# A change to a kernel

A Trainium2 kernel in raw Bass. Each change is traced through the code before it is run; then its result is given, and at the end why.

## The inputs

From the reference program:

~~~python
D_MODEL = 1024
BATCH = 1
SEQ = 256
DEPTH = 1
CHUNK = 64
N_MEM = 256
SB_HEADS = 8
SB_HEAD_DIM = 64
SB_WIDTH = SB_HEADS * SB_HEAD_DIM
SB_BLOCK = 128
CONV_CH = 256
CONV_WIDTH = 31
SSM_CH = 256
SSM_GROUP = 16
SSM_GROUPS = SSM_CH // SSM_GROUP
SSM_STATE = 64
MIX_WIDTH = SB_WIDTH + CONV_CH + SSM_CH
IN_PROJ = 3 * SB_WIDTH + 2 * CONV_CH + SSM_CH
XA_HEADS = 4
XA_HEAD_DIM = D_MODEL // XA_HEADS
XA_WIDTH = XA_HEADS * XA_HEAD_DIM
FFN_HIDDEN = ((int(math.ceil(8 * D_MODEL / 3)) + 255) // 256) * 256
EPS = 1e-6
CTX_LEN = 256
GRID_W = 64
ML_WIDTH = D_MODEL // 2
ML_HEADS = 4
ML_HEAD_DIM = ML_WIDTH // ML_HEADS
ML_CHUNK = 128
GLA_WIDTH = D_MODEL - ML_WIDTH
GLA_HEADS = 4
GLA_DV = GLA_WIDTH // GLA_HEADS
GLA_KEY_WIDTH = GLA_WIDTH // 2
GLA_DK = GLA_KEY_WIDTH // GLA_HEADS
GLA_RANK = 16
GLA_TAU = 16.0
GLA_CHUNK = 64
CONV_W = 3
MIX_WIDTH_2 = ML_WIDTH + GLA_WIDTH
P_TOTAL = sum(PROJ_WIDTHS)
PEER_HEADS = 8
PEER_NKEYS = 128
PEER_TOPK = 16
PEER_QDIM = 256
def setup_inputs(seed=0):
    out = dict(first_inputs(seed))
    for name, value in second_inputs(seed + 1).items():
        if name != "x":
            out[name + "_2"] = value
    return out
def setup_inputs(seed=0):
    import zlib
    import numpy as np
    out = dict(_drawn_inputs(seed))
    spreads = {}
    factors = {'norm_mix_g': 3.025,
     'sb_q_norm_g': 8.0,
     'sb_k_norm_g': 8.0,
     'conv_dw_b': 2.975,
     'conv_ln_g': 5.95,
     'conv_ln_b': 6.282,
     'ssm_lam_re': 8.0,
     'ssm_b_re': 2.695,
     'ssm_c_re': 2.701,
     'branch_norm_g': 3.648,
     'norm_xa_g': 8.0,
     'norm_mem_g': 8.0,
     'xa_q_norm_g': 8.0,
     'xa_k_norm_g': 8.0,
     'norm_ffn_g': 4.634,
     'ctx_2': 2.835,
     'b_mod_2': 4.27,
     'norm1_g_2': 8.0,
     'ml_norm_g_2': 200.0,
     'gla_lr_w2_2': 2.88,
     'gla_alpha_b_2': 21.824,
     'gla_norm_g_2': 41.558,
     'norm2_g_2': 64.0,
     'norm_f_g_2': 24.328,
     'c_ctx_2': 2.979,
     'ml_conv_w_2': 8.0}
    for name, (base, spread) in spreads.items():
        noise = np.random.default_rng([zlib.crc32(name.encode()), seed]).standard_normal(out[name].shape)
        drawn = base * np.exp(spread * noise) if base else spread * noise
        out[name] = jnp.asarray(drawn.astype(out[name].dtype))
    for name, factor in factors.items():
        out[name] = (out[name] * factor).astype(out[name].dtype)
    return out
~~~

## The kernel

This version passes the check below. Parts that the changes do not touch are left out, as marked.

~~~python
from contextlib import ExitStack
import math
import concourse.bass as bass
from concourse import mybir
ALU = mybir.AluOpType
ACT = mybir.ActivationFunctionType
AX = mybir.AxisListType
F32 = mybir.dt.float32
F32R = mybir.dt.float32r
U32 = mybir.dt.uint32
I32 = mybir.dt.int32
P = 128
D = 1024
KD = D // P
T = 256
# ... lines 16 to 54 left out
        self.number, self.bank, self.takers, self.rank = {}, {}, {}, {}
# ... lines 56 to 58 left out
    def add(self, key, takers, banked=True, upper=0):
# ... lines 60 to 63 left out
        before = None
# ... lines 65 to 90 left out
    return slice(P, T) if (direction, block) == (0, 3) else slice(0, P) if (direction, block) == (1, 2) else slice(0, T)
def program(nc, d):
    plan = Products()
    items, released = [], []
    halves_, halves_released = [], []
    first_items, first_made = [], []
    with ExitStack() as ctx:
        def sb(name, shape, dt=F32):
            t = ctx.enter_context(nc.sbuf_tensor(name, shape, dt))
            return t[tuple(slice(0, n) for n in shape)]
        def sem(name):
            return ctx.enter_context(nc.semaphore(name))
        x = sb("x", [P, KD, T])
        par = sb("par", [P, NPAR])
        ones = sb("ones", [P, P])
        eps = sb("eps", [P, 1])
        eps2 = sb("eps2", [P, 1])
        pick = sb("pick", [P, 8])
        mod = sb("mod", [P, 6, KD, 2])
        gain = sb("gain", [P, 3, KD])
        assert COLS["norm2_g"][0] + 6 == T and COLS["normf_g"][0] >= T
        acts = [par[:, 0:T], sb("acts", [P, T])]
        kept_acts = nc.dram_tensor("kept_acts", (NE, P, T), F32, kind="Internal").ap()
        shapes = {"ring": [P, RING, SLOT], "hh": [P, 2, KD, T], "tables": [P, 2, P], "idx": [P, 3, T]}
        big_parts = {"head": [P, KD * T + 2 * 512 + KD * 32], "hid_low": [P, FB, T], "gates": [P, 4, T],
                     "hid_high": [P, FB, T], "ffn_h": [P, 2, KD, T], "ffn_w": [P, 2, 3, SLOT]}
        big_parts["tail"] = [P, NE * T - sum(math.prod(shape[1:]) for shape in big_parts.values())]
        def views(prefix, dt, shapes):
            with ExitStack() as place:
                handles = {n: place.enter_context(nc.sbuf_tensor(prefix + n, shape, dt)) for n, shape in shapes.items()}
            return {n: t[tuple(slice(0, w) for w in shapes[n])] for n, t in handles.items()}
        whole = views("", F32, {"big": [P, NE * T], **shapes})
        split = views("split_", F32R, {**big_parts, **shapes})
        big, ring = whole["big"], whole["ring"]
        places, at = {}, 0
        for place in sorted(FIRST_HIGH + (XO_LOW, XO_HIGH, MIXED)):
# ... lines 127 to 132 stand in the diff
        ident, iota = tables[:, 0], tables[:, 1]
        idx = whole["idx"]
        ps = ctx.enter_context(nc.psum_tensor("ps", [P, 8, 512], F32))
        sums = ps[:, 4:8, :].rearrange("p b (h t) -> p (b h) t", t=T)
        def col(name, i=0, parts=P):
            at, n = COLS[name]
            assert i < n
            return par[0:parts, at + i:at + i + 1]
        def cols(name):
            at, n = COLS[name]
            return par[:, at:at + n]
        area = Area(big, NE * T)
        sq = area.take(KD, T)
        std = area.take(2, 512)
        weight_sums = std.rearrange("p h (d t) -> p h d t", d=2)
        cond = area.take(KD, 32)
        first = area.at
        lower = area.take(P)
        pair1 = area.take(P)
        qk = area.take(8, T)
        v_sb = area.take(TB, 512)
        u = area.take(2, T)
        glu_e = area.take(2, T)
        pad = area.take(2, CW - 1 + T)
        conv = area.take(2, T)
        cvo = area.take(2, T)
        ssb = area.take(4, NS, 16)
        sm = area.take(24, NS)
        bb = area.take(2, 2, 4, 32)
        bb_t = area.take(2, 2, P)
        bbt = area.take(2, NS, 16)
        cc = area.take(3, NS, 32)
        ramp = area.take(T)
        area.take(-area.at % 16)
        trig_at = area.at
        trig = area.take(2, NS, T)
        bu = area.take(2, NS, T)
        rot = area.take(2, NS, T)
        rot2 = area.take(NS, T)
        ys = area.take(2, T)
        g_e = area.take(2, T)
# ... lines 174 to 194 left out
        hid_low, hid_high = split["hid_low"], split["hid_high"]
        fh_high, fh_low = (split["ffn_h"][:, i] for i in range(2))
        fw_high, fw_low = (split["ffn_w"][:, i] for i in range(2))
# ... lines 198 to 207 left out
        lat_high, lat_low = split["head"][:, 0:KD * T].rearrange("p (k t) -> p k t", k=KD), split["hh"][:, 1]
        ctx_high, ctx_low = split["ring"][:, RING - 1, :].rearrange("p (k t) -> p k t", k=KD), split["hh"][:, 0]
# ... lines 210 to 225 left out
        rows2 = area.take(2, T)[0:36]
# ... lines 227 to 233 left out
        g_rows = area.take(6, 512)[0:36]
# ... lines 235 to 255 left out
        query_in = split["hid_high"].rearrange("p j t -> p (j t)")
# ... lines 257 to 263 left out
        split_slots = split["ring"].rearrange("p s (n w) -> p (s n) w", n=2)
# ... lines 265 to 267 left out
        h_high, h_low = split["hh"][:, 0], split["hh"][:, 1]
# ... lines 269 to 271 left out
        memory_high, memory_low = split["hh"][:, 1], split["hh"][:, 0]
        mixed_high, mixed_low = rounded_at(FIRST_HIGH[4]), rounded_at(MIXED)
        query_sq = big[:, QUERY_SQ:QUERY_SQ + KD * T].rearrange("p (k t) -> p k t", k=KD)
        xq_high, xq_low = split["hh"][:, 1], split["hh"][:, 0]
# ... lines 276 to 280 left out
        std_f = idx[:, 0, :]
        h_std = idx[:, 1, :]
# ... lines 283 to 287 left out
        made = sem("product_made")
# ... lines 289 to 291 left out
        def flag(name):
            if name not in flags:
                flags[name] = sem(name)
            return flags[name]
# ... lines 296 to 303 left out
        def first_tiles(n):
            at = first_items[n]
            high = first_high[n % 3 if n < 14 else 3 + (n - 14) % 3]
            return at, ring[:, at % RING, :], high, split["ring"][:, at % RING, :]
# ... lines 308 to 314 left out
            def link(self, ins):
                self.n += 1
                ins.then_inc(chain[self.name], 1)
                self.eng.wait_ge(chain[self.name], self.n)
# ... lines 319 to 328 left out
            def wait(self, name, n=1):
                self.eng.wait_ge(flag(name), n)
        block = ctx.enter_context(nc.Block())
        @block.tensor
        def _(pe):
# ... lines 334 to 374 left out
            def mm(out, lhsT, rhs, start=True, stop=True):
                return nc.tensor.matmul(out, lhsT, rhs, start=start, stop=stop, skip_group_check=True)
# ... lines 377 to 485 left out
            for i in range(4):
                last = nc.tensor.transpose(bank[:, i * P:(i + 1) * P],
                                           bb[:, i // 2, i % 2, :, :].rearrange("p c h -> p (c h)"), ident[:, :])
# ... lines 489 to 564 left out
            for i in (0, 2, 1, 3):
                bank = begin(("qk_r", i), "dve")
                for j in range(2):
                    for n in range(2):
                        row = 32 * ((2 * i + j) % 4) + 16 * n
                        last = mm(bank[64 * n:64 * n + 64, j * T:(j + 1) * T], ident[:, row:row + 1].to_broadcast([P, 64]),
# ... lines 571 to 613 left out
            def inverses_of_heads(name, at):
                pe.wait_ge(flag(name + "_inverse"), 1)
                for i in range(2):
                    bank = begin((name + "_r", i), "dve")
                    for j in range(2):
                        row = 32 * (2 * i + j)
                        last = mm(bank[:, j * T:(j + 1) * T], ident[:, row:row + 1].to_broadcast([P, P]), std[:, at, 0:T])
# ... lines 621 to 696 left out
            def turn_probs(hd):
                pe.wait_ge(flag("xa_probs_ready"), hd + 1)
                bank = begin(("xpt", hd), "act")
                for m in range(2):
                    for b in range(TB):
                        at = m * T + b * P
                        last = nc.tensor.transpose(bank[:, at:at + P], xp[:, hd % 2, b, m * P:(m + 1) * P], ident[:, :])
# ... lines 704 to 791 left out
                        bank = begin((name, m), "act", upper=upper)
                        three(bank[:, 0:T], w, ctx_high, ctx_low, True)
                    three(bank[:, T:], w, lat_high, lat_low, False).then_inc(made, 1)
                    release_half(w)
            def project_lat(name, i, upper=0):
                bank = begin((name, i), "act", upper=upper)
                ws = [next_half("w2_" + name, i, m) for m in range(2)]
                for m in range(2):
                    last = three(bank[:, m * T:(m + 1) * T], ws[m], lat_high, lat_low, m == 0)
                last.then_inc(made, 1)
                release_half(*ws)
            keys_of("mk", MH)
            for i in range(2):
                project_lat("mq", i)
            after("gates", "act")
            pe.wait_ge(flag("lr_loaded"), 16)
            for i in range(4):
                bank = begin(("alpha", i), "dve")
                mm(bank, lr_w[:, i // 2, (i % 2) * P:(i % 2) * P + P], glr).then_inc(made, 1)
            def values_of(name, b, ws, upper=0):
                bank = begin((name, b), "act", upper=upper)
                high, low = (ctx_high, ctx_low) if b < 2 else (lat_high, lat_low)
                at = slice(b % 2 * P, b % 2 * P + P)
                for k in range(KD):
                    if k % 2 == 0:
                        w_high_, w_low_ = half_split(ws[k // 2], 2)
                    mm(bank, high[:, k, at], w_high_[:, k % 2, :], k == 0, False)
                    mm(bank, high[:, k, at], w_low_[:, k % 2, :], False, False)
                    last = mm(bank, low[:, k, at], w_high_[:, k % 2, :], False, k == KD - 1)
                last.then_inc(made, 1)
            wv = [next_half("w2_mv", i // 2, i % 2) for i in range(4)]
            for b in range(4):
                values_of("mv", b, wv)
            release_half(*wv)
            pe.wait_ge(flag("gate_rows_ready"), 1)
            bank = begin("gcol", "act")
# ... lines 828 to 842 stand in the diff
                        at = (2 * seg + b) * P
                        last = mm(bank[:, b * T:(b + 1) * T], mk_t[:, hd, at:at + P], mq_t[:, hd, :])
                    last.then_inc(made, 1)
            def values(hd):
                for dr in range(2):
                    if dr == 0:
                        pe.wait_ge(flag("scores_ready"), hd + 1)
                    else:
                        after(("ms", hd, 1))
                    bank = begin(("mn", hd, dr), "dve")
                    parts = [(0, 0), (1, 0), (2, 0), (3, P)] if dr == 0 else [(0, 0), (1, 0), (3, 0), (2, 0)]
                    for half in range(2):
                        if half:
                            pe.wait_ge(flag("weights_summed"), 2 * hd + dr + 1)
                            last = mm(bank[:, T:], ones, weight_sums[:, hd % 2, dr, :])
                            continue
                        for n, (b, lo) in enumerate(parts):
                            hi = P if (dr == 1 and b == 2) else T
                            mm(bank[:, lo:hi], mv[:, b, hd * P:(hd + 1) * P], dec[:, hd % 2, dr, b, lo:hi], n == 0, n == 3)
                    last.then_inc(made, 1)
            def gla_keys():
                pe.wait_ge(flag("gla_ready"), 1)
                for i in range(4):
                    bank = begin(("kd", i), "act", upper=1)
                    for b in range(4):
                        last = nc.tensor.transpose(bank[:, b * P:(b + 1) * P], la[:, i, b * P:(b + 1) * P], ident[:, :])
                    last.then_inc(made, 1)
            def gla_scores():
                pe.wait_ge(flag("gla_ready"), 2)
                for j in range(2):
                    bank = begin(("att", j), "act", upper=1)
                    rows_ = slice(64 * j, 64 * j + 64)
                    for c in range(4):
                        for dr in range(2):
                            for hp in range(2):
                                i = 2 * dr + hp
# ... lines 879 to 960 left out
            for i in range(PH):
# ... lines 962 to 986 left out
                if i == 1:
                    after("peer_sum")
                    bank = begin("peer_tokens", "dve")
                    for b in range(TB):
                        last = mm(bank[:, b:b + 1], query_std[:, b * P:(b + 1) * P], ident[:, 0:1])
# ... lines 992 to 1005 left out
            def turn_keys(b):
# ... lines 1007 to 1009 left out
                for i in range(3):
                    last = nc.tensor.transpose(ps[:, 4 + b, i * P:(i + 1) * P], keys3[:, i, b].rearrange("p h k -> p (h k)"),
                                               ident[:, :])
# ... lines 1013 to 1048 left out
            def turn_sums(tb):
                for k in range(KD):
                    if k % 4 == 0:
                        after(("expert_sum", tb, k // 4))
                    last = nc.tensor.transpose(turned[:, tb, k, :], token_sums[:, tb, k * P:(k + 1) * P], ident[:, :])
# ... lines 1054 to 1193 left out
        def _(dve):
# ... lines 1195 to 1199 left out
            def rounded_off(out, f, tmp):
                link(v.tensor_scalar(tmp, f, MAGIC, None, ALU.add))
                link(v.tensor_scalar(tmp, tmp, MAGIC, None, ALU.subtract))
                link(v.tensor_tensor(out, f, tmp, ALU.subtract))
# ... lines 1204 to 1214 left out
            link(v.tensor_scalar(s_k, s_k, MAGIC, None, ALU.subtract))
# ... lines 1216 to 1233 left out
            link(v.tensor_scalar(s_ar, s_ar, 1.0, None, ALU.subtract))
# ... lines 1235 to 1244 left out
            link(v.tensor_tensor(s_fi, s_fi, s_t, ALU.subtract))
# ... lines 1246 to 1252 left out
            link(v.tensor_tensor(bbt[:, 0], bbt[:, 0], bbt[:, 1], ALU.subtract))
# ... lines 1254 to 1276 left out
            for i in range(2):
                v.tensor_tensor(trig[:, i], trig[:, i], rot[:, i], ALU.subtract).then_inc(flag("turns_ready"), 1)
# ... lines 1279 to 1304 left out
            link(v.tensor_tensor(rot[:, 1], rot[:, 1], rot2, ALU.subtract))
# ... lines 1306 to 1311 left out
            for c in range(NS):
                for i in range(2):
                    last = v.tensor_tensor_scan(rot[:, i, c, :], s_mag[:, c:c + 1].to_broadcast([P, T]), rot[:, i, c, :],
# ... lines 1315 to 1318 left out
            link(v.tensor_tensor(bu[:, 0], bu[:, 0], rot2, ALU.subtract))
# ... lines 1320 to 1359 left out
            def exponents(hd):
# ... lines 1361 to 1363 left out
                s.took(("later", hd), v.tensor_tensor(z_w[:, hd % 4, :], z_s[:, hd % 4, :], bank[:, 0:384],
                                                           ALU.subtract))
                s.after(("later", hd))
            def first_low(*ns):
                for n in ns:
                    _, raw_, high, low = first_tiles(n)
                    s.wait("weights_rounded", n + 1)
                    v.tensor_tensor(low, raw_, high.bitcast(F32), ALU.subtract).then_inc(flag("weights_split"), 1)
# ... lines 1372 to 1377 left out
            v.tensor_tensor(memory_low, other, memory_high.bitcast(F32), ALU.subtract).then_inc(flag("memory_split"), 1)
# ... lines 1379 to 1425 left out
            v.tensor_tensor(mixed_low, mixed, mixed_high.bitcast(F32), ALU.subtract).then_inc(flag("mixed_split"), 1)
# ... lines 1427 to 1435 left out
            for k in range(KD):
                s.wait("h_xa", k + 1)
                v.scalar_tensor_tensor(xq_low[:, k, :], x[:, k, :], col("xa_g", k), xq_high[:, k, :].bitcast(F32),
                                       ALU.mult, ALU.subtract).then_inc(flag("h_xa_low"), 1)
# ... lines 1440 to 1453 left out
            def outputs(hd):
# ... lines 1455 to 1457 left out
                s.took(("xo", hd), v.tensor_tensor(xo_low[:, two, :], bank.rearrange("p (a t) -> p a t", a=2),
                                                   xo_high[:, two, :].bitcast(F32), ALU.subtract))
# ... lines 1460 to 1470 left out
            def ffn_low(n):
                q = n % 3
                s.wait("weights_rounded", len(first_items) + n + 1)
                v.tensor_tensor(fw_low[:, q, :], ring[:, (ffn_at + n) % RING, :], fw_high[:, q, :].bitcast(F32),
                                ALU.subtract).then_inc(flag("weights_split"), 1)
# ... lines 1476 to 1494 left out
            v.tensor_tensor(fh_low, h, fh_high.bitcast(F32), ALU.subtract).then_inc(flag("ffn_h_split"), 1)
# ... lines 1496 to 1504 left out
            for i, (scale, which, g_) in enumerate(((1, 0, "norm1_g"), (1, 1, "norm1_g"), (4, 0, "norm2_g"))):
                v.scalar_tensor_tensor(gain[:, i, :], mod[:, scale, :, which], 1.0, cols(g_), ALU.add, ALU.mult)\
                    .then_inc(flag("gain_ready"), 1)
            s.wait("gain_ready", 3)
            def hidden_low(j):
                s.wait("hid_high_ready", j + 1)
                v.tensor_tensor(hid_low[:, j, :], hid[:, j, :], hid_high[:, j, :].bitcast(F32), ALU.subtract)\
# ... lines 1512 to 1526 left out
            def half_low(*ns):
                for n in ns:
                    raw_, high, low = half_tiles(n)
                    s.wait("halves_high", n + 1)
                    v.tensor_tensor(low, raw_, high.bitcast(F32), ALU.subtract).then_inc(flag("halves_split"), 1)
            s.wait("ctx_high_ready")
            v.tensor_tensor(ctx_low, other, ctx_high.bitcast(F32), ALU.subtract).then_inc(flag("ctx_split"), 1)
# ... lines 1534 to 1545 left out
            def lat_remainder(k):
                s.wait("lat_high_ready", k + 1)
                v.scalar_tensor_tensor(lat_low[:, k, :], h[:, k, :], mod[:, 0, k, 0:1], lat_high[:, k, :].bitcast(F32),
                                       ALU.add, ALU.subtract).then_inc(flag("lat_split"), 1)
# ... lines 1550 to 1554 left out
            f_raw, f_log, f_sum, gd, run = (g_rows[:, i] for i in (1, 2, 5, 3, 4))
# ... lines 1556 to 1563 left out
            one = lambda r: ones[r, 0:1].to_broadcast([r.stop - r.start, T])
            def running(dst, src, r, part, backwards, op, initial, by):
                lo, hi = part
                a, b = dst[r, lo:hi], src[r, lo:hi]
                if backwards:
                    a, b = a[:, ::-1], b[:, ::-1]
                return v.tensor_tensor_scan(a, one(r) if by is None else b, b, initial, *op)
            add_, max_ = (ALU.mult, ALU.add), (ALU.max, ALU.max)
            ctx_, lat_ = (0, T), (T, 2 * T)
            running(f_sum, f_raw, fwd, ctx_, True, add_, 0.0, None)
            running(f_sum, f_raw, fwd, lat_, False, add_, 0.0, None)
            running(f_sum, f_raw, bwd, ctx_, False, add_, 0.0, None)
            link(running(f_sum, f_raw, bwd, lat_, True, add_, 0.0, None))
            s.after("gates", "act")
            i_gate = g_rows[:, 0]
            link(v.tensor_tensor(gd[:, 0:T], i_gate[:, 0:T], f_raw[:, 0:T], ALU.subtract))
            link(v.tensor_tensor(gd[:, 0:T], gd[:, 0:T], f_sum[:, 0:T], ALU.add))
            v.tensor_tensor(gd[:, T:], i_gate[:, T:], f_sum[:, T:], ALU.subtract).then_inc(flag("gate_rows_ready"), 1)
            s.wait("gate_rows_ready")
            link(v.tensor_reduce(run[:, 0:1], gd[:, 0:T], AX.X, ALU.max))
            running(run, gd, fwd, lat_, False, max_, run[fwd, 0:1], 1)
            link(running(run, gd, bwd, lat_, True, max_, run[bwd, 0:1], 1))
            m_row = run[:, T:]
            link(v.tensor_tensor(m_row, m_row, f_sum[:, T:], ALU.add))
            link(v.tensor_scalar(m_row, m_row, 0.0, None, ALU.max))
            v.tensor_tensor(rows2[:, 0], f_sum[:, T:], m_row, ALU.subtract).then_inc(flag("m_rows_ready"), 1)
            def short_conv(dst, src, c):
                w0, w1, w2 = (col("conv_w", 8 * j + c) for j in range(3))
                link(v.tensor_scalar(dst, src, w1, None, ALU.mult))
                spans = []
                if dst.shape[1] == 2 * T:
                    spans.append((dst[:, 1:T], src[:, 0:T - 1], dst[:, 0:T - 1], src[:, 1:T]))
                    dst, src = dst[:, T:2 * T], src[:, T:2 * T]
                d4, s4 = (t.rearrange("p (r n) -> p r n", n=64) for t in (dst, src))
                spans.append((d4[:, :, 1:], s4[:, :, :-1], d4[:, :, :-1], s4[:, :, 1:]))
                for d1, s1, _, _ in spans:
                    last = v.scalar_tensor_tensor(d1, s1, w0, d1, ALU.mult, ALU.add)
                link(last)
# ... lines 1602 to 1607 stand in the diff
                last = short_conv(mk_t[:, c, :], mk_raw[:, c, :], 4 + c)
                if c == 0:
                    half_low(8)
                if c == 2:
                    half_low(9)
            last.then_inc(flag("conv2_ready"), 1)
            def convolved_query(c):
                s.after(("mq", c // 2), "act")
                return short_conv(mq_t[:, c, :], mq_raw[:, c, :], c)
            half_low(10)
            convolved_query(0)
            for i in range(4):
                if i == 2:
                    half_low(11)
                bank = s.product(("alpha", i))
                s.took(("alpha", i), v.tensor_scalar(la[:, i, :], bank, col("alpha_b", i), None, ALU.add))
            half_low(12)
            s.after(("alpha", 3))
            v.tensor_scalar(cs, la, -CLIP, None, ALU.max).then_inc(flag("alpha_clipped"), 1)
# ... lines 1627 to 1636 stand in the diff
                    a, b, r = a[:, ::-1], b[:, ::-1], r[:, ::-1]
                last = v.tensor_tensor_scan(a, r, b, 0.0, ALU.mult, ALU.add)
            link(last)
            for dr in range(2):
                c4 = cs[:, 2 * dr:2 * dr + 2, :].rearrange("p i (c n) -> p (i c) n", n=GC)
                end = c4[:, :, 63:64] if dr == 0 else c4[:, :, 0:1]
                v.tensor_tensor(la[:, 2 * dr:2 * dr + 2, :].rearrange("p i (c n) -> p (i c) n", n=GC),
                                end.to_broadcast([P, 16, GC]), c4, ALU.subtract)
                for i in (2 * dr, 2 * dr + 1):
                    lat = cs[:, i, T:].rearrange("p (c n) -> p c n", n=GC)
                    mid = lat[:, :, 32 - dr:33 - dr]
                    last = v.tensor_tensor(q_in[:, i, :].rearrange("p (c n) -> p c n", n=GC), lat,
                                           mid.to_broadcast([P, 4, GC]), ALU.subtract)
            last.then_inc(flag("gla_diffs_ready"), 1)
            half_low(13)
            def decayed_keys():
                s.after(("gk", 1), "act")
                s.wait("gla_exps_ready", 4)
                for dr in range(2):
                    at = slice(2 * dr, 2 * dr + 2)
                    last = v.tensor_tensor(la[:, at, :], la[:, at, :], gk_t, ALU.mult)
                last.then_inc(flag("gla_ready"), 1)
            def decayed_queries():
                s.after(("gq", 0), "act")
                for dr in range(2):
                    at = slice(2 * dr, 2 * dr + 2)
                    v.tensor_tensor(k_in[:, at, :], k_in[:, at, :], gk_t[:, :, T:], ALU.mult)
                    v.tensor_tensor(q_in[:, at, :], q_in[:, at, :], gq_t, ALU.mult)
                    last = v.tensor_tensor(q_st[:, at, :], q_st[:, at, :], gq_t, ALU.mult)
                last.then_inc(flag("gla_ready"), 1)
            def latent_decays(hd):
                for dr in range(2):
                    bank = s.product(("row", hd, dr))
                    s.after(("row", hd, dr), "act")
                    r = 32 * dr + hd
                    for b in (2, 3):
# ... lines 1673 to 1764 left out
            def query_low(n):
                s.wait("weights_rounded", before_queries + n + 1)
                v.tensor_tensor(fw_low[:, n % 3, :], ring[:, (queries_at + n) % RING, :], fw_high[:, n % 3, :].bitcast(F32),
                                ALU.subtract).then_inc(flag("weights_split"), 1)
# ... lines 1769 to 1771 left out
            v.tensor_tensor(query_low_in[:, :, T:], mod[:, 3], query_high_in[:, :, T:].bitcast(F32), ALU.subtract)\
# ... lines 1773 to 1780 left out
            for k in range(KD):
                s.wait("query_in_high", k + 2)
                v.scalar_tensor_tensor(query_low_in[:, k, 0:T], x[:, k, :], gain[:, 2, k:k + 1],
                                       query_high_in[:, k, 0:T].bitcast(F32), ALU.mult, ALU.subtract)\
# ... lines 1785 to 1807 left out
            for k in range(KD):
                s.wait("h_high_ready", k + 1)
                v.scalar_tensor_tensor(h_low[:, k, :], h[:, k, :], mod[:, 3, k, 0:1], h_high[:, k, :].bitcast(F32),
                                       ALU.add, ALU.subtract).then_inc(flag("h_split"), 1)
# ... lines 1812 to 1817 left out
            def low_of(kind, c, q):
                tile, high, low = (u_tile, u_high, u_low) if kind == "u" else (v_tile, v_high, v_low)
                dve.wait_ge(flag(kind + "_high_ready"), c + 1)
                v.tensor_tensor(low[:, q, :], tile[:, q, :], high[q].bitcast(F32), ALU.subtract)\
# ... lines 1822 to 1845 left out
            def best_of_pairs(b):
# ... lines 1847 to 1850 left out
                v.tensor_tensor(keys3[:, 2, b], bv[:, b], bv[:, b, :, 0:1].to_broadcast([P, PH, TOPK]), ALU.subtract)\
# ... lines 1852 to 1882 left out
            def one_hot(n):
                if n >= 4:
                    dve.wait_ge(w_made, n - 3)
                for q in range(4):
                    at = 4 * n + q
                    v.tensor_scalar(hot[n % 4][:, q, 0, :], iota, idx[:, 0, at:at + 1], idx[:, 2, at:at + 1],
                                    ALU.is_equal, ALU.mult)
                last = v.tensor_tensor(hot[n % 4][:, :, 1, :], iota.unsqueeze(1).broadcast_to([P, 4, NE]),
                                       idx[:, 1, 4 * n:4 * n + 4].unsqueeze(2).broadcast_to([P, 4, NE]), ALU.is_equal)
# ... lines 1892 to 1906 left out
            def low_weighted(c, q):
                dve.wait_ge(flag("w_high_ready"), c + 1)
                v.tensor_tensor(w_low[:, q, :], weighted_[:, q, :], w_high[:, q, :].bitcast(F32), ALU.subtract).then_inc(e_ready, 1)
# ... lines 1910 to 1951 left out
        def _(act):
# ... lines 1953 to 1956 left out
            def std_of(key, count, n=T, at=0, added=eps):
                bank = s.product(key)
                s.took(key, a_(std[:, at, 0:n], bank[:, 0:n], ACT.Sqrt, bias=added[:, :], scale=1.0 / count))
            def copy_out(key, dst, src=None, scale=1.0):
                bank = s.product(key)
                s.took(key, a_(dst, bank if src is None else src(bank), ACT.Copy, scale=scale))
# ... lines 1963 to 1965 left out
            a_(sm[:, 0, :], cols("log_dt"), ACT.Exp).then_inc(flag("ssm_dt_ready"), 1)
            s.wait("ssm_a_ready")
            a_(sm[:, 4, :], sm[:, 1, :], ACT.Exp).then_inc(flag("mag_ready"), 1)
# ... lines 1969 to 1979 left out
            for i in (6, 7):
                a_(sm[:, i, :], sm[:, i, :], ACT.Sin, scale=TURN).then_inc(flag("ssm_trig_ready"), 1)
            s.wait("constants_ready", 6)
            for c in range(NS):
                last = a_(trig[:, 1, c, :], ramp, ACT.Copy, scale=sm[:, 5, c:c + 1])
            s.link(last)
            a_(trig[:, 0], trig[:, 1], ACT.Copy, bias=0.25).then_inc(flag("turns_scaled"), 1)
            def mod_row(r):
# ... lines 1988 to 1990 left out
                a_(mod_rows[:, r % 2, :], mod_sum[:, r, :], ACT.Copy).then_inc(flag("mod_rows_ready"), 1)
# ... lines 1992 to 2002 left out
            for i in range(2):
                t = trig[:, i].rearrange("p c t -> p (c t)")
                a_(t, t, ACT.Sin, scale=TURN).then_inc(flag("trig_ready"), 1)
            for b in range(TB):
                copy_out(("v", b), v_sb[:, b, :])
            for i in range(4):
                bank = s.product(("qk", i))
                a_(qk[:, 2 * i:2 * i + 2, :], halves(bank), ACT.Copy)
                s.took(("qk", i), squares(sq[:, 2 * i:2 * i + 2, :], halves(bank)))
            s.after(("qk", 3), "act")
            a_(sm[:, 21, 0:1], sm[:, 0, 0:1], ACT.Copy).then_inc(flag("squares_ready"), 1)
# ... lines 2014 to 2022 left out
            a_(memory_high, other, ACT.Copy).then_inc(flag("memory_split"), 1)
# ... lines 2024 to 2029 left out
            def round_first(*ns):
                for n in ns:
# ... lines 2032 to 2039 left out
                    a_(high, raw_, ACT.Copy).then_inc(flag("weights_rounded"), 1)
# ... lines 2041 to 2044 left out
            def log1p_exp(heads):
                for hd in heads:
                    s.wait("z_clipped", hd + 1)
                    z = z_e[:, hd % 4, :]
                    last = a_(z, z, ACT.Exp)
# ... lines 2050 to 2053 left out
            def exp_weights(hd):
                s.wait("exponents_masked", 2 * (hd + 1))
                w = z_w[:, hd % 4, :]
                a_(w, w, ACT.Exp).then_inc(flag("sb_weights_ready"), 1)
            def heads_out(pair):
                bank = s.product(("o", pair))
                a_(mixed[:, pair, :], bank[:, 0:T], ACT.Copy)
# ... lines 2061 to 2092 left out
            a_(sm[:, 21, 0:1], sm[:, 0, 0:1], ACT.Copy).then_inc(flag("branch_squares_ready"), 1)
# ... lines 2094 to 2098 left out
            for n, part in enumerate((slice(6, 8), slice(4, 6), slice(0, 4))):
                s.wait("mixed_ready", n + 1)
                a_(mixed_high[:, part, :], mixed[:, part, :], ACT.Copy).then_inc(flag("mixed_split"), 1)
# ... lines 2102 to 2106 left out
            for i in range(4):
# ... lines 2108 to 2112 left out
                for k in (2 * i, 2 * i + 1):
                    a_(xq_high[:, k, :], x[:, k, :], ACT.Copy, scale=col("xa_g", k)).then_inc(flag("h_xa"), 1)
            for i in range(4):
                pair = slice(2 * i, 2 * i + 2)
                a_(query_sq[:, pair, :], x[:, pair, :], ACT.Square, scale=(EPS * XD / D) ** 0.5)\
                    .then_inc(flag("xa_sum_squares"), 1)
            round_first(12)
            def heads_raw(key, i, dst):
                bank = s.product((key, i))
                a_(dst[:, 2 * i:2 * i + 2, :], halves(bank), ACT.Copy)
# ... lines 2123 to 2128 left out
            a_(xs[:, 0, 0:1], eps[:, :], ACT.Copy).then_inc(flag("squares_ready"), 1)
            std_of("xq_sum", XD, T, 0, eps2)
            def exps(hd):
# ... lines 2132 to 2135 left out
                for b in range(TB):
                    last = a_(xp[:, hd % 2, b, :], bank[:, b * T:(b + 1) * T], ACT.Exp, bias=xs[:, hd, 2 + b:3 + b],
                              scale=1.0 / 16, accum_out=xs[:, hd, 4 + b:5 + b])
# ... lines 2139 to 2155 left out
            def ffn_high(n):
# ... lines 2157 to 2160 left out
                a_(fw_high[:, n % 3, :], ring[:, at % RING, :], ACT.Copy).then_inc(flag("weights_rounded"), 1)
# ... lines 2162 to 2165 left out
            def scaled_high(i):
                pair = slice(2 * i, 2 * i + 2)
                s.wait("h_ffn", 2 * i + 2)
                a_(fh_high[:, pair, :], h[:, pair, :], ACT.Copy).then_inc(flag("ffn_h_high_ready"), 2)
# ... lines 2170 to 2173 left out
            for j in range(FB):
# ... lines 2175 to 2178 left out
                gate = f_both[:, j % 2, 0, :]
                a_(gate, gate, ACT.Silu).then_inc(flag("silu_ready"), 1)
                s.wait("hid_ready", j + 1)
                a_(hid_high[:, j, :], hid[:, j, :], ACT.Copy).then_inc(flag("hid_high_ready"), 1)
            for n in range(FB + 3, FB + FB // 2):
                ffn_high(n)
            def half_high(*ns):
                for n in ns:
                    raw_, high, _ = half_tiles(n)
                    act.wait_ge(flag(f"half_in_slot{HALF_SLOTS[n % 5]}"), 16 * (n // 5 + 1))
                    a_(high, raw_, ACT.Copy).then_inc(flag("halves_high"), 1)
            s.wait("other_ready", 2)
            act.wait_ge(made, released[max(n for n in range(items.index(None)) if n % RING == RING - 1)])
            a_(ctx_high, other, ACT.Copy).then_inc(flag("ctx_high_ready"), 1)
            half_high(0, 1)
            squares_by_pair("lat_sum", lambda i: s.wait("x_added", i + 1) if i < 3 else
                            s.after(("ffn_out", FB // 2 - 1), "dve"))
            half_high(2)
            act.dma_start(lr_w, d["lr_w"]).then_inc(flag("lr_loaded"), 16)
            std_of("lat_sum", D, T, 0)
            for k in range(KD):
                s.wait("h_lat", k + 1)
                a_(lat_high[:, k, :], h[:, k, :], ACT.Identity, bias=mod[:, 0, k, 0:1]).then_inc(flag("lat_high_ready"), 1)
            half_high(3, 4)
            bank = s.product("gates")
            a_(g_rows[:, 0], bank[0:36, :], ACT.Identity, bias=col("ig_b", 0, 36))
            s.after("gates", "dve")
            copy_out("gates", glr, lambda b: b)
            s.wait("f_clipped")
            s.link(a_(g_rows[:, 2], g_rows[:, 2], ACT.Exp, scale=-1.0))
            a_(g_rows[:, 2], g_rows[:, 2], ACT.Ln, bias=1.0).then_inc(flag("f_log_ready"), 1)
            for c in range(MH):
                copy_out(("mk", c), mk_raw[:, c, :])
                half_high(5 + c)
            copy_out(("mq", 0), mq_raw[:, 0:2, :], halves)
            half_high(9, 10)
# ... lines 2215 to 2221 stand in the diff
            for b in range(2):
                copy_out(("mv", b), mv[:, b, :])
            half_high(13)
            s.wait("conv2_ready", 2)
            a_(mk_t, mk_t, ACT.Silu).then_inc(flag("mkq_ready"), 1)
            a_(mq_t, mq_t, ACT.Silu).then_inc(flag("mkq_ready"), 1)
            for b in range(2, 4):
                copy_out(("mv", b), mv[:, b, :])
            copy_out("gcol", gcol.rearrange("p b r -> p (b r)"), lambda b: b[:, 0:4 * 36])
            s.wait("gla_diffs_ready")
            done = flag("gla_exps_ready")
            a_(k_in, q_in, ACT.Exp, scale=-1.0)
            a_(q_st, cs[:, :, T:], ACT.Exp).then_inc(done, 1)
            a_(q_in, q_in, ACT.Exp).then_inc(done, 1)
            half_high(14)
            a_(la, la, ACT.Exp).then_inc(done, 1)
            ends = cs.rearrange("p (d i) (c n) -> p d i c n", d=2, n=GC)
            for dr in range(2):
                last = a_(e_end[:, 2 * dr:2 * dr + 2, :], ends[:, dr, :, :, 63 if dr == 0 else 0], ACT.Exp)
            last.then_inc(done, 1)
            def exps_of_decays(hd):
                for dr in range(2):
                    bank = s.product(("row", hd, dr))
                    if hd >= 2:
                        s.after(("mn", hd - 2, dr), "dve")
                        if dr:
                            s.wait("ml_heads_ready", hd - 1)
                    a_(floor[:, hd % 2, dr, :], bank[:, T:], ACT.Copy)
                    r = 32 * dr + hd
                    for b in range(2):
                        last = a_(dec[:, hd % 2, dr, b, :], bank[:, 0:T], ACT.Exp, bias=gcol[:, b, r:r + 1])
                    s.took(("row", hd, dr), last)
                for dr in range(2):
                    s.after(("row", hd, dr), "dve")
                    for b in (2, 3):
                        e = dec[:, hd % 2, dr, b, seen_part(dr, b)]
                        last = a_(e, e, ACT.Exp)
# ... lines 2259 to 2268 left out
            copy_out(("gq", 0), gq_t, halves, scale=GC ** -0.5)
# ... lines 2270 to 2280 left out
            for j in range(2):
                bank = s.product(("att", j))
                for odd in range(2):
# ... lines 2284 to 2286 left out
                    last = a_(dst, n, ACT.Copy)
# ... lines 2288 to 2304 left out
            for pair in range(2):
                two = glh[:, 2 * pair:2 * pair + 2, :]
                bank = s.product(("go", pair))
                a_(two, halves(bank), ACT.Copy)
# ... lines 2309 to 2313 left out
            def query_high(n):
# ... lines 2315 to 2318 left out
                a_(fw_high[:, n % 3, :], ring[:, at % RING, :], ACT.Copy).then_inc(flag("weights_rounded"), 1)
# ... lines 2320 to 2322 left out
            a_(query_high_in[:, :, T:], mod[:, 3], ACT.Copy).then_inc(flag("query_in_high"), 1)
            for i in range(4):
                s.after(("mix2_out", i), "dve")
                for k in (2 * i, 2 * i + 1):
                    a_(query_high_in[:, k, 0:T], x[:, k, :], ACT.Copy, scale=gain[:, 2, k:k + 1])\
# ... lines 2328 to 2334 left out
            def high_u(c, q, i, first_=False):
# ... lines 2336 to 2340 left out
                a_(u_high[q], u_tile[:, q, :], ACT.Copy).then_inc(flag("u_high_ready"), 1)
            def high_v(c, q, i, first_=False):
# ... lines 2343 to 2345 left out
                a_(v_high[q], v_tile[:, q, :], ACT.Copy).then_inc(flag("v_high_ready"), 1)
            def high_weighted(c, q, first_=False):
# ... lines 2348 to 2350 left out
                a_(w_high[:, q, :], weighted_[:, q, :], ACT.Copy).then_inc(flag("w_high_ready"), 1)
# ... lines 2352 to 2362 left out
            def exp_weights_of(b):
                s.wait("best_ready", b + 1)
                w3 = keys3[:, 2, b]
                a_(w3, w3, ACT.Exp).then_inc(flag("best_exp_ready"), 1)
            def keep_keys(b):
                copy_out(("keys3", b), idx[:, :, b * P:(b + 1) * P], lambda bk: bk[:, 0:3 * P].rearrange("p (i t) -> p i t", i=3))
            def keep_weights(t, n, half):
                act.wait_ge(w_made, n + 1)
                a_(g_all[:, t:t + 4, :], ps[:, 2 + half, :].rearrange("p (t e) -> p t e", e=NE), ACT.Copy).then_inc(w_read, 1)
# ... lines 2372 to 2384 left out
            for b in range(TB):
                for g in range(4):
                    copy_out(("psc", b, g), psc[:, b, 4 * g:4 * g + 4, :].rearrange("p j e -> p (j e)"),
                             scale=token_inverse[:, b:b + 1])
# ... lines 2389 to 2420 left out
            a_(idx[:, 1, 0:1], eps[:, :], ACT.Sqrt)
# ... lines 2422 to 2434 left out
            def final_std(tb):
                key = ("final_sum", tb)
                s.took(key, a_(std_f[:, tb * P:(tb + 1) * P], s.product(key)[:, 0:P], ACT.Sqrt, bias=eps[:, :],
                               scale=1.0 / D))
# ... lines 2439 to 2444 left out
        def _(pool):
# ... lines 2446 to 2458 left out
            g.memset(pair1[64:P, 64:P], 1.0).then_inc(ready, 1)
            s.wait("constants_ready", 3)
            link(g.memset(ident[:, :], 0.0))
            g.affine_select(ident[:, :], ident[:, :], pattern=[[-1, P]], compare_op=ALU.not_equal, fill=1.0, base=0,
                            channel_multiplier=1).then_inc(ready, 1)
            link(g.memset(lower, 1.0))
            g.affine_select(lower, lower, pattern=[[-1, P]], compare_op=ALU.is_ge, fill=0.0, base=0,
                            channel_multiplier=1).then_inc(ready, 1)
            link(g.memset(pick, 0.0))
            pick4 = pick.rearrange("p (j c) -> p j c", c=2)
            g.affine_select(pick4, pick4, pattern=[[-32, 4], [-1, 2]], compare_op=ALU.not_equal, fill=1.0, base=0,
                            channel_multiplier=1).then_inc(ready, 1)
            s.wait("turns_scaled")
            for i in (1, 0):
                link(g.tensor_scalar(rot[:, i], trig[:, i], 1.0, MAGIC, ALU.mult, ALU.add))
                g.tensor_scalar(rot[:, i], rot[:, i], 1.0, -MAGIC, ALU.mult, ALU.add).then_inc(flag("turns_rounded"), 1)
            def before_query(tile, name, fill=0.0):
                for at in (0, T):
                    t = tile[:, at:at + P]
                    g.affine_select(t, t, pattern=[[1, P]], compare_op=ALU.is_gt, fill=fill, base=0,
                                    channel_multiplier=-1).then_inc(flag(name), 1)
            def mask_softplus(hd):
                s.wait("z_max_ready", hd + 1)
                before_query(z_p[:, hd % 4, :], "softplus_ready")
            def mask_exponents(hd):
                s.after(("later", hd), "dve")
                before_query(z_w[:, hd % 4, :], "exponents_masked", NEVER)
            for first_ in (0, 4):
                for hd in range(first_, first_ + 4):
                    mask_softplus(hd)
                for hd in range(first_, first_ + 4):
                    mask_exponents(hd)
            s.wait("squares_ready", 5)
            for n in (4, 2, 1):
                last = g.tensor_tensor(sq[:, 0:n, :], sq[:, 0:n, :], sq[:, n:2 * n, :], ALU.add)
                if n > 1:
# ... lines 2495 to 2500 stand in the diff
            g.memset(chunks[:, 1, :, GC - 1], 0.0).then_inc(flag("reset_ready"), 1)
            def seen(t, sign, base, n, name):
                g.affine_select(t, t, pattern=[[sign, n]], compare_op=ALU.is_ge, fill=0.0, base=base,
                                channel_multiplier=-sign).then_inc(flag(name), 1)
            for hd in range(MH):
                e = dec[:, hd % 2]
                s.wait("decays_ready", 2 * hd + 1)
                seen(e[:, 0, 2, :], 1, 0, T, "decays_masked")
                seen(e[:, 0, 3, P:T], 1, 0, P, "decays_masked")
                s.wait("decays_ready", 2 * hd + 2)
                seen(e[:, 1, 2, 0:P], -1, 0, P, "decays_masked")
                seen(e[:, 1, 3, :], -1, P, T, "decays_masked")
                if hd >= 2:
                    pool.wait_ge(made, number(("mn", hd - 2, 1)))
                for dr in range(2):
                    if dr == 0:
                        s.wait("scores_ready", hd + 1)
                    else:
                        s.after(("ms", hd, 1), "dve")
                    total_, whole_, half_ = weight_sums[:, hd % 2, dr, :], 2 + dr, slice(P, T) if dr == 0 else slice(0, P)
                    link(g.tensor_tensor(total_, e[:, dr, 0, :], e[:, dr, 1, :], ALU.add))
                    link(g.tensor_tensor(total_, total_, e[:, dr, whole_, :], ALU.add))
                    g.tensor_tensor(total_[:, half_], total_[:, half_], e[:, dr, 5 - whole_, half_], ALU.add)\
                        .then_inc(flag("weights_summed"), 1)
            pool.wait_ge(made, number(("ms", MH - 1, 1)))
            g.memset(att, 0.0).then_inc(flag("att_zeroed"), 1)
            s.wait("att_zeroed")
            pool.wait_ge(made, number(("mn", MH - 2, 1)))
            g.memset(q_z[64:P, 0], 0.0).then_inc(flag("q_zeroed"), 1)
            s.wait("q_zeroed", 1)
            g.memset(q_z[0:64, 1], 0.0).then_inc(flag("q_zeroed"), 1)
            s.wait("q_zeroed", 2)
            for j in range(2):
                s.after(("att", j), "act")
                for dr in range(2):
                    t = att[:, j, dr].rearrange("p b h t -> p (b h) t")
# ... lines 2537 to 2625 left out
~~~

## The check

Each version is built for the chip and then run in the instruction-level simulator with its race detector on. The run must end, and the outputs must be finite and agree with the reference within bounds. A version can fail by a data race, a semaphore race, a deadlock, NaN or inf, wrong values, a read of memory that it has not written, or a refusal by the build. The simulator fills memory that was never written with NaN and refuses most reads of bytes that still belong to an earlier tile.

## Change 1, to the kernel above

~~~diff
--- before.py
+++ after.py
@@ -127,6 +127,8 @@
             places[f"gap{at}"], places[place] = [P, place - at], [P, SLOT]
             at = place + SLOT
         first_parts = views("first_", F32R, {str(n): w for n, w in places.items() if w[1]})
+        row_parts = sb("row_parts", [P, 2 * T], F32R)
+        pairs = sb("pairs", [P, 64], F32R)
         hh = whole["hh"]
         other, h = hh[:, 0], hh[:, 1]
         tables = whole["tables"]
@@ -828,15 +830,14 @@
             for b in range(4):
                 last = nc.tensor.transpose(bank[:, 36 * b:36 * b + 36], g_rows[:, 3, b * P:(b + 1) * P], ident[0:36, 0:36])
             last.then_inc(made, 1)
-            pe.wait_ge(flag("m_rows_ready"), 2)
+            pe.wait_ge(flag("m_rows_ready"), 3)
             def similarities(hd):
                 if hd == 0:
                     pe.wait_ge(flag("mkq_ready"), 2)
                 for dr in range(2):
                     r = 32 * dr + hd
                     bank = begin(("row", hd, dr), "act", "dve")
-                    mm(bank.rearrange("p (a t) -> p a t", a=2), ident[0:36, r:r + 1].to_broadcast([36, P]),
-                       rows2).then_inc(made, 1)
+                    mm(bank, pairs[0:100, r:r + 1].to_broadcast([100, P]), row_parts[0:100, :]).then_inc(made, 1)
                 for seg in range(2):
                     bank = begin(("ms", hd, seg), "dve")
                     for b in range(2):
@@ -1602,6 +1603,7 @@
                 for _, _, d1, s1 in spans:
                     last = v.scalar_tensor_tensor(d1, s1, w2, d1, ALU.mult, ALU.add)
                 return last
+            v.tensor_tensor(pairs[:, :], ident[:, 0:64], ident[:, 64:P], ALU.add)
             half_low(5, 6, 7)
             for c in range(MH):
                 s.after(("mk", c), "act")
@@ -1627,10 +1629,13 @@
             for c in range(1, 4):
                 last = convolved_query(c)
             last.then_inc(flag("conv2_ready"), 1)
+            s.wait("m_rows_ready", 2)
+            v.tensor_tensor(row_parts[64:100, :], rows2.rearrange("p a t -> p (a t)"), row_parts[0:36, :].bitcast(F32),
+                            ALU.subtract).then_inc(flag("m_rows_ready"), 1)
             s.wait("alpha_log_ready")
             link(v.scalar_tensor_tensor(la, cs, -1.0, la, ALU.mult, ALU.min))
             link(v.tensor_scalar(la, la, 1.0 / 16, None, ALU.mult))
-            s.wait("reset_ready", 2)
+            s.wait("reset_ready", 3)
             for i in range(4):
                 a, b, r = cs[:, i, :], la[:, i, :], reset[:, i // 2, :]
                 if i >= 2:
@@ -2215,7 +2220,9 @@
             copy_out(("mq", 1), mq_raw[:, 2:4, :], halves)
             half_high(11, 12)
             s.wait("m_rows_ready")
-            a_(rows2[:, 1], g_rows[:, 4, T:], ACT.Exp, scale=-1.0).then_inc(flag("m_rows_ready"), 1)
+            s.link(a_(rows2[:, 1], g_rows[:, 4, T:], ACT.Exp, scale=-1.0))
+            s.wait("reset_ready")
+            a_(row_parts[0:36, :], rows2.rearrange("p a t -> p (a t)"), ACT.Copy).then_inc(flag("m_rows_ready"), 1)
             s.wait("alpha_clipped")
             s.link(a_(cs, cs, ACT.Exp, scale=-1.0))
             a_(cs, cs, ACT.Ln, bias=1.0).then_inc(flag("alpha_log_ready"), 1)
@@ -2495,6 +2502,7 @@
                     link(last)
             last.then_inc(flag("squares_folded"), 1)
             s.after(("ffn_out", FB // 2 - 1), "dve")
+            g.memset(row_parts[:, :].bitcast(F32), 0.0).then_inc(flag("reset_ready"), 1)
             link(g.memset(reset, 1.0))
             chunks = reset.rearrange("p d (c n) -> p d c n", n=GC)
             g.memset(chunks[:, 0, :, 0], 0.0).then_inc(flag("reset_ready"), 1)
~~~

### Trace

1. Hunks in order.
   - Allocation: `row_parts` [128, 512] F32R takes 2048 B per partition. `pairs` [128, 64] F32R takes 256 B.
   - PE: the wait on `m_rows_ready` goes from 2 to 3. The `("row", hd, dr)` product becomes `pairs[0:100, r]` broadcast against `row_parts[0:100, :]`.
   - DVE: `pairs` is written before `half_low(5, 6, 7)`.
   - DVE: a wait for `m_rows_ready` 2, a subtract into `row_parts[64:100]` that makes the third increment, and `reset_ready` raised from 2 to 3.
   - ACT: Exp is linked, then a wait for `reset_ready` 1, then a Copy into `row_parts[0:36]` that increments.
   - Pool: a memset of `row_parts` that increments `reset_ready` first.

2. Arithmetic of the product. `pairs[p, r] = ident[p, r] + ident[p, 64 + r]`.
   - The column index is `r = 32 * dr + hd`, with first value 0, a middle value 3 and last value 35. For r = 35 the ones sit at p = 35 and p = 99.
   - `row_parts` holds the rounded rows at 0:36 and the remainders at 64:100, so p = 35 and p = 99 give high plus low of row 35.
   - Rows 36 to 63 are zero from the memset, and `pairs` is zero there for r < 36.
   - Columns 0:T are `rows2[:, 0]` and T: are `rows2[:, 1]`, as in the old `a=2` view. ACT still reads `bank[:, 0:T]` and `bank[:, T:]`. The values hold.

3. Does the count on `m_rows_ready` hold?
   - DVE makes 1 on `rows2[:, 0]`. ACT waits for 1, runs Exp under `s.link`, and makes 2 on the Copy. DVE waits for 2 and makes 3. Each increment waits on the one before, so each wait has one set of increments that meets it.
   - The Copy reads both halves of `rows2`: the first is covered by the wait for 1, the second by the link. DVE's subtract is covered by 2. PE's wait for 3 covers all of `row_parts`.

4. Is `pairs` ordered before PE, given that it carries no increment? DVE writes it, then many linked DVE instructions follow before increment 3. The Trainium skill states that the VectorE queue is strict FIFO, and the waits of those links separate the write from the third increment. Its input `ident` was finished by Pool under `constants_ready`. PE had used `ident` for products that DVE consumed long before this line, so the read of `ident` is ordered through them.

5. Can `reset_ready` be met by a wrong increment?
   - Pool makes 1 on the `row_parts` memset. Then `link(g.memset(reset, 1.0))` waits for that memset, and 2 and 3 come from the two `chunks` memsets.
   - The Q7 cores are not ordered against each other between consecutive instructions, but each core takes its own instructions in order and completion needs all eight. Completion of the linked `reset` memset therefore implies completion of the `row_parts` memset.
   - ACT's wait for 1 needs the first increment, and DVE's wait for 3 needs all of them. No other printed line waits on this flag.

6. Is there a cycle?
   - PE at 3 needs DVE past `convolved_query(3)`. That needs ACT's copy of `("mq", 1)` and the four alpha banks, all issued by PE earlier.
   - ACT at `m_rows_ready` 1 needs DVE's rows, made before the convolutions. ACT at `reset_ready` needs Pool, which waits only for `ffn_out`.
   - `half_low(12)` needs `half_high(11, 12)`, which stands before ACT's wait. ACT's later `alpha_clipped` was made before DVE's new wait.
   - The printed lines show no ring of waits.

7. Operand forms.
   - The DVE subtract has both inputs at partition 0 and its output at 64, 36 rows, so the inputs share a quadrant.
   - The product has K = 100 and 512 fp32 columns, one bank.
   - The memset writes through `.bitcast(F32)` bytes that the product reads as F32R. Whether the builder wants every F32R operand produced as F32R is a question the Trainium skill does not say anything about. Zero is exact in either case.

8. Does the space exist? The new bytes are 2304 per partition, and the surrounding code saves space hard: `acts = [par[:, 0:T], ...]` aliases 1 KiB, `std_f` lives in `idx`, and `kept_acts` is spilled to DRAM. Sizes in bytes:
   - `g_all[:, t:t + 4, :]` filled from a 512-column bank viewed with `e=NE` gives NE = 128, so `big` is 128 * 256 * 4 = 131072.
   - `ctx_high`, one ring slot, has the shape of `other`, [8, 256], so SLOT = 2048 and a slot is 8192.
   - `hh` 16384, `x` 8192, `idx` 3072, `tables` 1024, `acts` 1024, `ones` 512, `mod` 384, `gain` 96, `pick` 32, the two eps tiles 8.
   - `par` holds `normf_g` at T or later, 8 columns, after `norm2_g` which ends at column 258: at least 266 columns, 1064.
   - Without the ring this is 162864.

9. The value of `RING` is in lines left out. The limit is about 208 KiB after the DMA scratch, as the Trainium skill's SBUF page states.
   - Six slots: 162864 + 49152 = 212016, leaving at most about 800 before the change. With 2304 more it is 214320, over by about 1,500.
   - Five slots: 203824, and the addition fits.
   - Which is it? Slot `RING - 1` is given to the context, while the five entries of `HALF_SLOTS` hold halves. Five further slots with raw and rounded halves side by side would make six, though this layout is not printed.
   - The aliasing of `par` saves 1024. With six slots and no aliasing the total would be 213040, about 200 over the limit, so that trick would be needed exactly there. With five slots it would buy nothing. The evidence leans to six, but it is inference.

10. Weighing. Ordering, counts and values all close on printed lines. The riskiest new access is PE's read of `row_parts[0:100]`, closed by `pe.wait_ge(flag("m_rows_ready"), 3)`. What stays open is decided at the build: 2304 more bytes in a memory that looks nearly full, and secondly the F32R operand zeroed as F32. A refusal by the build would come before any run, and is the likeliest failure. The forecast is a refusal for lack of space, held with moderate confidence because `RING` is not printed.

Verdict before the run: the build refuses it (chance of passing: 42 in 100).

### Result

The version failed with a data race.

~~~text
RaceCondition: Single-core race (core 0)
WRITE(row_parts) without proper synchronization with prior op READ(big) which is PE instruction #2890, but this WRITE is only synchronized with PE instructions through #2865.
Prior Instruction I-3405 :  PE Matmult wait:S[lat_sum_squares]>=1 out=[dt.float32@ps_set:[[4096, 128], [1, 256]]] in=[dt.float32@big_set:[[32768, 128], [1, 256]], dt.float32@ones_set:[[128, 128], [1, 128]]] start_tensor_calc=True stop_tensor_calc=False tile_size=(128, 128) tile_position=(0, 0) 
Current Instruction I-12487 :  PL Memset wait:S[products_taken_by_vector]>=69 out=[dt.float32@row_parts_set:[[512, 128], [1, 512]]] mode=Const constant=0  update:S[reset_ready]++1
~~~

## Trying a fix

The message sets Pool's memset of `row_parts` against PE #2890, the `lat_sum` product reading the squares at the start of `big`; the memset is ordered only through PE #2865. These are two names for the same bytes. `views` closes its own `ExitStack`, so its space is free again, and `whole`, `split` and `first_parts` all start at one address. The change calls `sb` for `row_parts` and `pairs` after them, so both land on `big`. `pairs` has the same slip. More waits would not give either tile bytes of its own. `pairs` can be allocated before `views`. Another 2048 bytes there likely would not fit, so `row_parts` takes all partitions of the old `rows2` slot, through a gapped view, and the raw rows move to `g_rows[:, 0]`, whose last printed read precedes them.

~~~diff
--- before.py
+++ after.py
@@ -109,4 +109,5 @@
         mod = sb("mod", [P, 6, KD, 2])
         gain = sb("gain", [P, 3, KD])
+        pairs = sb("pairs", [P, 64], F32R)
         assert COLS["norm2_g"][0] + 6 == T and COLS["normf_g"][0] >= T
         acts = [par[:, 0:T], sb("acts", [P, T])]
@@ -128,6 +129,4 @@
             at = place + SLOT
         first_parts = views("first_", F32R, {str(n): w for n, w in places.items() if w[1]})
-        row_parts = sb("row_parts", [P, 2 * T], F32R)
-        pairs = sb("pairs", [P, 64], F32R)
         hh = whole["hh"]
         other, h = hh[:, 0], hh[:, 1]
@@ -226,5 +225,7 @@
         area.at = max(area.at, late + 10 * 512)
         rows2_at = area.at
-        rows2 = area.take(2, T)[0:36]
+        row_at = area.at
+        area.take(2, T)
+        row_parts = views("rows_", F32R, {"gap": [P, row_at], "parts": [P, 2 * T]})["parts"]
         gcol = area.take(4, 36)
         e_end = area.take(4, 8)
@@ -235,4 +236,5 @@
         area.at = late
         g_rows = area.take(6, 512)[0:36]
+        rows2 = g_rows[:, 0].rearrange("p (a t) -> p a t", a=2)
         glr = area.take(512)
         lr_w = area.take(2, T)
~~~

`pairs` no longer shares bytes, and `row_parts` sits where `rows2` had to survive until the last `row` product, clear of `sq`. The order of gate reads, raw rows, rounding and subtract follows the existing waits. Space grows by only 256 bytes per partition. Remaining risks are a left-out tenant of the `rows2` slot at the time of the early memset, a left-out use of `rows2` or `g_rows[:, 0]`, and alignment of the gapped view. A pass is somewhat more likely than not. Chance of passing: 62 in 100.

The patched version passed the check.

The pass confirms separate bytes for `pairs` and a quiet place for `row_parts`; the patched version was not run on a chip. It cures the fault and keeps the whole change, with the memset's wait as it was. It gives up 256 bytes per partition and the gate rows in `g_rows[:, 0]`. That the slot is free at the memset, and that 2048 bytes more would not fit, were guesses at left-out lines. With room, allocating `row_parts` beside `pairs` would also do.

## Why change 1 failed

A write must be ordered after every earlier read or write of the same bytes, whatever tensor names them. The shared bytes here come from `with ExitStack() as place:` inside `views`. Before the change, the printed `sb` calls all stood before the first `views`, and nothing printed was allocated in SBUF after `first_parts`, so the overlaps were only the intended ones.

A chip's results could be harmed too (not run): the bytes really coincide and engines synchronise only through semaphores. Also, `pairs` would replace `lat_high[:, 2, 0:64]` before the products of halves 5 to 7 read it, likely giving wrong values even without a race.

The trace in hindsight. Step 8 went wrong. It counted 2304 bytes as added to `big` and the ring, assuming that tensors made by `views` stay reserved. The sum itself recounts correctly, but it is the wrong model for the added bytes, so step 9's "over by about 1,500" and step 10's refusal fall with it. The build accepted the kernel.

Step 6 noted that Pool "waits only for `ffn_out`" and used it only against a cycle; no step asked which bytes that memset overwrites. Step 10 called the read of `row_parts` closed by `m_rows_ready`, which says nothing about aliases. Its sentence that ordering, counts and values all close was false: no step ordered the writes of `row_parts` and `pairs` after the reads of the bytes of `big` beneath them. The second doubt, the memset through `.bitcast(F32)`, stands in the patched version too and was accepted there.

To carry over. When a change allocates a tensor after a helper that opens and closes its own allocation stack, work out which released bytes the new tensor lands on, and check its writes against every access to those aliases: earlier ones must be ordered before them, and no later one may still need the old contents or overwrite the new tensor while it is in use.
